# A change to a kernel

A Trainium2 kernel in raw Bass. Each change is traced through the code before it is run; then its result is given, and at the end why.

## The inputs

From the reference program:

~~~python
D_MODEL = 1024
BATCH = 1
SEQ = 512
DEPTH = 1
HEAD_DIM = 64
MIX_WIDTH = D_MODEL
ATTN_WIDTH = MIX_WIDTH // 2
ATTN_Q_HEADS = ATTN_WIDTH // HEAD_DIM
ATTN_KV_HEADS = 2
KV_WIDTH = ATTN_KV_HEADS * HEAD_DIM
WINDOW = 128
ATTN_BLOCK = 128
RWKV_WIDTH = MIX_WIDTH // 4
RWKV_HEADS = RWKV_WIDTH // HEAD_DIM
DECAY_LORA = 64
ICLR_LORA = 64
RWKV_LN_EPS = 64e-5
GLA_VAL_WIDTH = MIX_WIDTH // 4
GLA_HEADS = 4
GLA_VAL_DIM = GLA_VAL_WIDTH // GLA_HEADS
GLA_KEY_WIDTH = GLA_VAL_WIDTH // 2
GLA_KEY_DIM = GLA_KEY_WIDTH // GLA_HEADS
GLA_GATE_LORA = 16
GLA_GATE_NORMALIZER = 16.0
GLA_CHUNK = 64
IN_SPLITS = (ATTN_WIDTH, KV_WIDTH, KV_WIDTH, ATTN_WIDTH,
             3 * RWKV_WIDTH, RWKV_WIDTH,
             GLA_KEY_WIDTH, GLA_KEY_WIDTH, GLA_VAL_WIDTH, GLA_VAL_WIDTH)
IN_WIDTH = 2 * ATTN_WIDTH + 2 * KV_WIDTH + 4 * RWKV_WIDTH + 2 * GLA_KEY_WIDTH + 2 * GLA_VAL_WIDTH
NORM_EPS = 1e-6
DEPTH_2 = 2
N_META = 16
BLOCK_Q = 128
ROPE_THETA = 10000.0
RMS_EPS = 1e-6
def setup_inputs(seed=0):
    out = dict(first_inputs(seed))
    for name, value in second_inputs(seed + 1).items():
        if name != "x":
            out[name + "_2"] = value
    return out
def setup_inputs(seed=0):
    import zlib
    import numpy as np
    out = dict(_drawn_inputs(seed))
    spreads = {}
    factors = {'attn_sinks': 4.357,
     'rwkv_mu_w': 8.0,
     'rwkv_a0': 4.001,
     'rwkv_k_k': 5.165,
     'rwkv_k_a': 2.887,
     'rwkv_ln_w': 3.394,
     'rwkv_ln_b': 4.687,
     'gla_gk_b': 3.448,
     'gla_norm_w': 3.373,
     'da_lambda_q1_2': 8.0,
     'da_subln_2': 3.265,
     'dsa_norm_2': 4.327,
     'dsa_idx_k_norm_2': 5.623,
     'ffn_norm_2': 2.877,
     'ffn_conv_b_2': 2.923}
    for name, (base, spread) in spreads.items():
        noise = np.random.default_rng([zlib.crc32(name.encode()), seed]).standard_normal(out[name].shape)
        drawn = base * np.exp(spread * noise) if base else spread * noise
        out[name] = __import__('jax').numpy.asarray(drawn.astype(out[name].dtype))
    for name, factor in factors.items():
        out[name] = (out[name] * factor).astype(out[name].dtype)
    return out
~~~

## The kernel

This version passes the check below. Parts that the changes do not touch are left out, as marked.

~~~python
import math
from contextlib import ExitStack
import numpy as np
from concourse import mybir
P = 128
D = 1024
KT = D // P
T1 = 512
META = 16
T2 = T1 + META
HALF = T2 // 2
KEEP = META - 4
TK = T2 - KEEP
HALF_K = TK // 2
FFN = 2816
# ... lines 16 to 22 stand in the diff
    ("ada_b", 24), ("norm_pre", 8), ("norm_post", 8), ("mu_rkv", 6), ("mu_w", 8), ("mu_a", 8),
    ("w0", 2), ("a0", 2), ("k_k", 2), ("k_a", 2), ("r_k", 2), ("ln_w", 2), ("ln_b", 2), ("gk_b", 1),
# ... lines 25 to 33 left out
N_ADA = 16
N_GATE = 8
N_IN1 = 26
N_OUT = 8
# ... lines 38 to 40 left out
N_DOWN = 3 * KT
S_IN1 = N_ADA
S_SPLIT = S_IN1 + 1
RING1 = RING // 2
S_OUT1 = S_IN1 + N_IN1
S_DA = S_OUT1 + N_OUT
# ... lines 47 to 53 left out
N_SLOTS = S_DOWN1 + N_DOWN
def build(nc, ins, out_t):
# ... lines 56 to 62 left out
    def sb(name, shape, dt=F32):
        return ctx.enter_context(nc.sbuf_tensor(name, shape, dt))
    def sem(name):
        return ctx.enter_context(nc.semaphore(name))
    class Steps:
        def __init__(self, eng, counter):
            self.eng, self.counter, self.n = eng, counter, 0
        def did(self, ins):
            ins.then_inc(self.counter, 1)
# ... lines 72 to 96 left out
    first = ExitStack()
    ARENA = 31040
    arena = first.enter_context(nc.sbuf_tensor("arena", [P, ARENA], F32))
    ring = first.enter_context(nc.sbuf_tensor("ring", [P, RING, KT * P], F32))
    hn_raw = first.enter_context(nc.sbuf_tensor("hn_raw", [P, KT * (T2 + 1)], F32))
# ... lines 102 to 107 stand in the diff
        def take(self, *dims):
            n = int(np.prod(dims))
            v = self.base[:, self.at:self.at + n]
            self.at += n
            assert self.at <= self.size, (self.at, self.size)
            names = "abcd"[:len(dims)]
            if len(dims) == 1:
                return v
            return v.rearrange("p (" + " ".join(names) + ") -> p " + " ".join(names), **dict(zip(names[:-1], dims[:-1])))
# ... lines 117 to 119 left out
    c1 = Carve(arena, ARENA)
# ... lines 121 to 138 left out
    gz = c1.take(T1)
    low = c1.take(T1)
    glow = c1.take(T1)
# ... lines 142 to 150 left out
    loraW = c1.take(KT, P)
# ... lines 152 to 154 left out
    gate_w = c1.take(D)
    h1_tail_at = c1.at
    c1.take(4, T1)
    cg = Carve(arena[:, att_at:ARENA], ARENA - att_at)
    g_b = norm_tmp[:, 0:T1]
    g_d = cg.take(2, T1)
    g_ql = cg.take(2, T1 // 2)
    g_sq = cg.take(2, T1)
    g_cols = cg.take(16)
    g_kl = cg.take(2, T1)
    g_vt = cg.take(4, 256)
# ... lines 166 to 172 stand in the diff
    g_kd = ch.take(T1)
    g_o = ch.take(2, T1)
    cr = Carve(arena[:, front:ARENA], ARENA - front)
# ... lines 176 to 206 left out
    lvlmask = first.enter_context(nc.sbuf_tensor("lvlmask", [P, 6, 64], F32))
    glamask = first.enter_context(nc.sbuf_tensor("glamask", [P, 7, T1 // 2], U8))
    diagmask = first.enter_context(nc.sbuf_tensor("diagmask", [P, P], U8))
    gblock = first.enter_context(nc.sbuf_tensor("gblock", [P, 256], F32))
    reset64 = first.enter_context(nc.sbuf_tensor("reset64", [P, T1], F32))
    reset128 = first.enter_context(nc.sbuf_tensor("reset128", [P, T1], F32))
    first.close()
    rounded = ExitStack()
    class Overlay:
        def __init__(self):
            self.at = 0
        def take(self, name, at, dims):
            if at > self.at:
                rounded.enter_context(nc.sbuf_tensor("ahead_of_" + name, [P, at - self.at], F32))
            self.at = at + int(np.prod(dims))
            return rounded.enter_context(nc.sbuf_tensor(name, [P, *dims], F32R))
    over = Overlay()
# ... lines 224 to 230 stand in the diff
    w_hi = sb("w_hi", [P, W_RING, KT * P], F32R)
    w_lo = sb("w_lo", [P, W_RING, KT * P], F32R)
# ... lines 233 to 237 left out
    arena2 = second.enter_context(nc.sbuf_tensor("arena2", [P, ARENA2], F32))
# ... lines 239 to 276 left out
    heads_out.enter_context(nc.sbuf_tensor("ahead_of_o_lo", [P, 2 * T2], F32))
    o_lo = heads_out.enter_context(nc.sbuf_tensor("o_lo", [P, KT, T2], F32R))
    heads_out.enter_context(nc.sbuf_tensor("ahead_of_o_hi", [P, ARENA2 - 8 * 2 * T2 - 10 * T2], F32))
    o_hi = heads_out.enter_context(nc.sbuf_tensor("o_hi", [P, KT, T2], F32R))
    heads_out.close()
    third = ExitStack()
    third.enter_context(nc.sbuf_tensor("tables_again", [P, 2 * T2], F32))
# ... lines 284 to 296 left out
    w_loaded = [sem(f"w_loaded{r}") for r in range(RING)]
    hi_loaded = [sem(f"hi_loaded{r}") for r in range(W_RING)]
    lo_summed = [sem(f"lo_summed{r}") for r in range(W_RING)]
    names = """once_dve once_pe once_act r_sums r_pointwise r_inputs r_norm_pe r_norm_dve r_norm_act slot_used params_in x_in consts_in meta_in out_stored dve_step act_step
        c_in c_silu x_in_2 cond_in ada_copied ada_cols lora_in gate_in gate_used norm_sq norm_sum norm_var norm_std hn_ready shift_diff lora_scaled
        lora_done in1_evac zeroed zero_cols
        s1_scores s1_soft s1_exp s1_prob s1_trans s1_pt s1_pv s1_out v1_trans v1_tok
        g_absz g_ln g_cum g_diff tables_in g_exp g_lvl g_score g_taken g_zero g_tr g_trc g_qk g_sc g_sd g_ops g_ost g_osq g_osum g_ovar g_done
                   r_prod r_masked r_tokps r_toksb
        r_n0 r_nready r_tps r_tsb r_xps x_upd r_wps r_wsb r_wtsb r_mps r_ups r_usb r_kps r_sps r_ssb r_dps r_dsb r_yps r_ysb
# ... lines 307 to 313 stand in the diff
    block = ctx.enter_context(nc.Block())
    def bank(b, n=T1):
# ... lines 316 to 339 left out
    def ring_slot(n):
        return ring[:, n % (RING if n < S_IN1 else RING1), :]
    def ring_loaded(n):
        if n < S_IN1:
# ... lines 344 to 352 stand in the diff
        return psum[:, 4 * i + b, :]
# ... lines 354 to 358 left out
        return rmask[:, 256:320].rearrange("p (a m) -> p a m", a=1).to_broadcast([P, n, 64])
# ... lines 360 to 368 stand in the diff
    def g_half(v, lv, late):
# ... lines 370 to 381 left out
    IDX_AT = {9: (0, 4), 10: (4, 8), 11: (8, 10), 12: (10, 12), 13: (12, 14), 14: (14, 16)}
    def idx_step(g, k):
        if g not in IDX_AT:
            return None
        first, end = IDX_AT[g]
# ... lines 387 to 398 left out
    DA_UNITS = [(hd, n) for hd in range(8) for n in range(4)]
# ... lines 400 to 406 left out
    def unit_cols(hd):
        first = DA_UNITS.index((hd, 0))
        return slice(first, first + 4)
# ... lines 410 to 415 left out
        return len(DA_ITEMS) + v + 1 + sum(x <= v for x in LAST_AT)
# ... lines 417 to 426 stand in the diff
    END = (slice(META, META + T1 // 2), slice(META + T1 // 2, T2))
# ... lines 428 to 435 left out
    def tensor_block2(pe):
        mm = nc.tensor.matmul
        def slot(n):
            r, count = w_turn(n)
            pe.wait_ge(lo_summed[r], count)
            return [w.rearrange("p (k m) -> p k m", k=KT) for w in split_at(n)]
# ... lines 442 to 444 left out
        def both(g, w, x, j, k, first, last, parts=ALL):
# ... lines 446 to 451 left out
        def norm_sum(v, parts=ALL):
            pe.wait_ge(S["sq_used"], (KT - 1) * (v - 1))
# ... lines 454 to 456 left out
        def project(s0, groups, v, free, after=None, parts=ALL, between=None):
            for g in groups:
                w = slot(s0 + g)
                free(g)
                for k in range(KT):
                    if g == 0:
                        pe.wait_ge(S["hn_ready"], hn_base(v) + k + 1)
                    last = both(g, w, (hn_hi, hn_lo), k, k, k == 0, k == KT - 1, parts)
                    if k == KT - 1:
                        last.then_inc(S["slot_used"], 1)
# ... lines 467 to 697 left out
        residual(S_DAO, 0, da_o_free, first=2)
# ... lines 699 to 758 left out
        def last_sum(a):
            pe.wait_ge(S["sq_used"], (KT - 1) * 5 + a)
# ... lines 761 to 763 left out
        for a in range(2):
            o = psum[:, 2 * ((KT - 1) % 3) + a, 0:T1 // 2]
            for k in range(FT):
                if a == 0 and k % 8 == 0:
                    w.append(slot(N_SLOTS - 3 + k // 8))
# ... lines 769 to 771 left out
                if a == 1 and k == 3:
# ... lines 773 to 800 stand in the diff
            if n == S_DSA + 6:
                pool.wait_ge(S["norm_var"], 5)
# ... lines 803 to 817 stand in the diff
        if n < S_DA + W_RING:
            act.wait_ge(S["slot_used"], S_DA)
        nc.scalar.activation(split_at(n)[1], split_at(n)[0].bitcast(F32), ACT.Copy, scale=-1.0).then_inc(S["w_negated"], 1)
    def act_block2(act):
# ... lines 822 to 827 left out
        act.dma_start(cosT, ins["cosT"]).then_inc(S["rope_in"], 16)
        act.dma_start(sinT, ins["sinT"]).then_inc(S["rope_in"], 16)
        def ahead(n):
            weight_high(act, n + W_RING - 1)
        def norm_tile(v, k, gain):
            t = tokens(v)
            if v < 6:
                A(hn_hi[:, k, t], h[:, k, t], ACT.Identity, scale=gain(k)).then_inc(S["x_hi"], 1)
            if k >= 3:
                act.wait_ge(S["sq_used"], (KT - 1) * (v - 2) + k - 2)
# ... lines 838 to 854 left out
        def to_tokens(j):
            act.wait_ge(S["v_tr"], 8 + j + 1)
            A(vtok[:, 0:4, j * P:(j + 1) * P], psum[:, 6, :].rearrange("p (n m) -> p n m", n=4), ACT.Copy)
            A(vtok[0:16, 4, j * P:(j + 1) * P], psum[0:16, 7, 0:P], ACT.Copy).then_inc(S["v_tok"], 1)
# ... lines 859 to 984 left out
        act.dma_start(cosT, ins["cosT"]).then_inc(S["rope_in"], 16)
        act.dma_start(sinT, ins["sinT"]).then_inc(S["rope_in"], 16)
# ... lines 987 to 989 left out
        act.wait_ge(S["slot_used"], S_DSA + 1)
# ... lines 991 to 995 left out
        for g in range(2, N_DSA):
            ahead(S_DSA + g)
            for u in range(*IDX_AT.get(g + 1, (0, 0))):
                act.wait_ge(S["i_sc"], u + 1)
                for c in range(2):
                    if u >= 2:
                        act.wait_ge(S["i_acc"], 2 * (u - 2) + c + 1)
                    A(idx_relu(u, c), idx_bank(u, c), ACT.Relu, scale=0.125).then_inc(S["i_relu"], 1)
# ... lines 1004 to 1015 left out
        for k in range(KT - 1):
            A(h[:, k, META:T2], h[:, k, META:T2], ACT.Identity, scale=col("final_norm", k)).then_inc(S["x_hi"], 1)
        act.wait_ge(S["sq_used"], (KT - 1) * 4 + KT - 3)
        for a in range(2):
            act.wait_ge(S["res_done"], 24 + KT + a)
            A(square(6, KT - 1)[:, END[a]], h[:, KT - 1, END[a]], ACT.Square).then_inc(S["norm_sq"], 1)
            if a == 0:
                act.wait_ge(S["norm_var"], 7)
# ... lines 1024 to 1032 stand in the diff
            t = tokens(v)
            if v < 6:
                ve.wait_ge(S["x_hi"], KT * v + k + 1)
                V.scalar_tensor_tensor(out=hn_lo[:, k, t], in0=h[:, k, t], scalar=gain(k), in1=hn_hi[:, k, t].bitcast(F32),
                                       op0=ALU.mult, op1=ALU.subtract).then_inc(S["hn_ready"], 1)
            if k:
                ve.wait_ge(S["norm_sq"], KT * v + k + 1)
                if k > 1:
                    ve.wait_ge(S["sq_used"], (KT - 1) * (v - 2) + k - 1)
                V.tensor_tensor(square_sum(v)[:, t], square_sum(v)[:, t], square(v, k)[:, t], ALU.add).then_inc(S["sq_used"], 1)
        def norm_scale(v):
# ... lines 1044 to 1047 left out
            elif v == 5:
# ... lines 1049 to 1061 left out
        def rope(i, s0, g):
            ve.wait_ge(S["slot_used"], s0 + g + 2)
# ... lines 1064 to 1094 left out
        def da_attention():
# ... lines 1096 to 1132 left out
            def variance(a, b, items):
                ve.wait_ge(S["hd_sum"], items)
                first = esum[:, 2 * a:2 * b:2]
# ... lines 1136 to 1140 left out
            def scale(hd):
# ... lines 1142 to 1147 left out
            def low(j):
# ... lines 1149 to 1180 left out
        def dsa_attention():
            def soft(v):
# ... lines 1183 to 1186 left out
                if p is None:
                    V.tensor_tensor_reduce(out=halves(dsa_prob(v, 0)), in0=psum[:, 2 * (v % 2):2 * (v % 2) + 2, 0:HALF], in1=halves(sel[:, 3, :]),
                                           scale=-0.125, scalar=BIG, op0=ALU.add, op1=ALU.min, accum_out=stat[:, v % 4, 0:1]).then_inc(S["a_max"], 2)
# ... lines 1190 to 1270 left out
                    V.tensor_tensor(c, u_c[:, (g - 1) % 4, t], c, ALU.mult).then_inc(S["prod_done"], 1)
# ... lines 1272 to 1389 left out
        def last_residual(a):
            ve.wait_ge(S["slot_used"], N_SLOTS - 2 + a)
            V.tensor_tensor(h[:, last, END[a]], h[:, last, END[a]], psum[:, 2 * (last % 3) + a, 0:T1 // 2], ALU.add).then_inc(S["res_done"], 1)
        def last_squares(a):
            ve.wait_ge(S["norm_sq"], KT * 7 + a)
            ve.wait_ge(S["sq_used"], last * 4 + last - 1)
            V.tensor_tensor(square_sum(6)[:, END[a]], square_sum(6)[:, END[a]], square(6, last)[:, END[a]], ALU.add).then_inc(S["sq_used"], 1)
# ... lines 1397 to 1399 left out
        def last_inverse(a):
            ve.wait_ge(S["norm_std"], 7 + a)
            V.reciprocal(rs[:, END[a]], rs[:, END[a]]).then_inc(S["final_done"], 1)
        def final(a, tiles):
            ve.wait_ge(S["final_done"], a * (KT + 1) + 1)
            for k in tiles:
                if k < KT - 1:
                    ve.wait_ge(S["x_hi"], KT * 6 + k + 1)
                    V.tensor_tensor(h[:, k, END[a]], h[:, k, END[a]], rs[:, END[a]], ALU.mult).then_inc(S["final_done"], 1)
                else:
                    V.scalar_tensor_tensor(out=h[:, k, END[a]], in0=h[:, k, END[a]], scalar=col("final_norm", k), in1=rs[:, END[a]],
                                           op0=ALU.mult, op1=ALU.mult).then_inc(S["final_done"], 1)
# ... lines 1412 to 1422 left out
    def _(sp):
        sp.dma_start(c_col, ins["c_col"]).then_inc(S["c_in"], 16)
        for k, half in ((0, "x_in"), (4, "x_in_2")):
            sp.dma_start(h[:, k:k + 4, META:T2], ins["xT"][:, k:k + 4, :]).then_inc(S[half], 16)
        for r in range(RING):
# ... lines 1428 to 1464 stand in the diff
                m = 4 * ((i - 8) % 2 if i < 10 else (i - 10) % 4) + r
                dst = (qi_sb if i < 10 else qs if i < 14 else kz)[:, m // 2, :]
                for half, src in enumerate((rope_t(i, 0), rope_t(i, 3))):
                    at = 64 * (m % 2) + 32 * half
                    sp.dma_start(dst[at:at + 32], src[32 * r:32 * r + 32, :]).then_inc(scattered[i % 2], 16)
        for i in range(8, 18):
            dsa_scatter(i)
        def store(a, k, end):
            sp.wait_ge(S["final_done"], (KT + 1) * a + 1 + end)
            sp.dma_start(out_t[:, k:end, END[a].start - META:END[a].stop - META], h[:, k:end, END[a]]).then_inc(S["out_stored"], 16)
# ... lines 1475 to 1477 left out
        sp.wait_ge(S["out_stored"], 16 * 6)
    @block.tensor
    def _(pe):
        mm = nc.tensor.matmul
        def slot(n):
# ... lines 1483 to 1489 stand in the diff
            mm(out, w[0][:, k, :], x_lo, start=False, stop=False)
            return mm(out, w[1][:, k, :], x_hi, start=False, stop=stop)
# ... lines 1492 to 1504 left out
        for q in range(4):
            for m in range(4 * q, 4 * q + 4):
                pe.wait_ge(w_loaded[m % RING], 16 * (m // RING + 1))
# ... lines 1508 to 1511 left out
            last.then_inc(S["slot_used"], 4)
# ... lines 1513 to 1522 left out
        def in1(item, g, between=None):
            w = split_slot(S_IN1 + g)
            free_bank(item)
            for k in range(KT):
                if g == 1:
                    pe.wait_ge(S["hn_ready"], KT + k + 1)
                last = three(in_bank(item), w, k, h1_hi(k), h1_lo(k), k == 0, k == KT - 1)
                if k == KT - 1:
                    last.then_inc(S["slot_used"], 1)
# ... lines 1532 to 1673 left out
        for lv in range(1, 8):
# ... lines 1675 to 1753 left out
        for lv in range(6):
# ... lines 1755 to 1825 left out
        for g in range(N_OUT):
            w = split_slot(S_OUT1 + g)
            for j, k in enumerate(MIX_ORDER):
                if g == 0:
                    pe.wait_ge(S["hn_ready"], 2 * KT + j + 1)
                last = three(bank(OUT_BANKS[g]), w, k, mix_hi(k), mix_lo(k), j == 0, j == KT - 1)
            last.then_inc(S["slot_used"], 1)
        pe.wait_ge(S["y_sum"], KT - 1)
# ... lines 1834 to 1836 left out
    def _(pool):
        g = nc.gpsimd
        g.memset(zb[:, :, 0:1], 0.0).then_inc(S["zeroed"], 1)
        def g_distance(lv):
            n = T1 // (2 << lv)
            e, b = g_e(lv), g_b.rearrange("p (n w) -> p n w", w=2 << lv)
# ... lines 1843 to 1860 stand in the diff
                    pool.wait_ge(S["r_masked"], 4 * i + 4)
                else:
                    pool.wait_ge(S["r_tps"], 2 * (lv - 2) + i + 1)
                    if lv == 2:
# ... lines 1865 to 1870 stand in the diff
        A = nc.scalar.activation
# ... lines 1872 to 1881 left out
        for q in range(4):
            act.wait_ge(S["slot_used"], 4 * q + 4)
            A(ada_row[:, q, :], psum[:, 2 + q, :], ACT.Copy).then_inc(S["ada_copied"], 1)
# ... lines 1885 to 1892 stand in the diff
            elif item == 0:
                act.wait_ge(S["lora_done"], 1)
            elif item < 13:
                act.wait_ge(S["lora_done"], 2 + item - 8)
            else:
                act.wait_ge(S["slot_used"], S_IN1 + item - 5 + 1)
            return in_bank(item)
        def evac(dst, item, func=ACT.Copy, part=slice(0, P), **kw):
# ... lines 1901 to 1907 stand in the diff
        evac(low[64:P, :], 0, part=slice(64, P)).then_inc(done, 1)
        ahead(1)
        take(1)
        evac(glow, 1).then_inc(done, 1)
# ... lines 1912 to 1928 left out
        evac(gz, 12, ACT.Identity, bias=col("gk_b")).then_inc(done, 1)
# ... lines 1930 to 1938 left out
        A(v1tok, psum[:, 7, 0:512].rearrange("p (a b) -> p a b", a=4), ACT.Copy).then_inc(S["v1_tok"], 1)
# ... lines 1940 to 1948 left out
        def s1_copy(u):
# ... lines 1950 to 1952 left out
            if u >= 2:
                act.wait_ge(S["s1_pv"], u - 1)
            A(pt1[:, u % 2, 0:w], psum[:, 6, 0:w], ACT.Copy).then_inc(S["s1_pt"], 1)
        LATE = ([(zb[:, j, 1:T1 + 1], 1.0) for j in range(6)] + [(gq, 32.0 ** -0.5), (gk, 1.0)] + [(gv[:, j, :], 1.0) for j in range(2)]
                + [(rgate[:, j, :], 1.0) for j in range(2)] + [(ggate[:, j, :], 1.0) for j in range(2)])
        def late(j):
# ... lines 1959 to 1961 left out
            evac(dst, ALONE + j, scale=f).then_inc(done, 1)
        def g_power(lv):
            act.wait_ge(S["g_diff"], lv + 1)
            A(g_e(lv), g_e(lv), ACT.Exp, scale=1.0 / 16).then_inc(S["g_exp"], 1)
# ... lines 1966 to 1969 left out
        for u in range(16):
            while 8 * taken + 7 <= 7 * u + 6 and taken < 14:
                late(taken)
                taken += 1
# ... lines 1974 to 1981 stand in the diff
        act.wait_ge(S["g_cum"], 2)
        A(g_d[:, 1, :], g_d[:, 1, :], ACT.Exp, scale=1.0 / 16).then_inc(S["g_exp"], 1)
        A(g_d[:, 0, :], g_b, ACT.Exp, scale=1.0 / 16).then_inc(S["g_exp"], 1)
        for j in range(2):
            act.wait_ge(S["g_tr"], j + 1)
# ... lines 1987 to 1994 stand in the diff
        for i in range(2):
            last = A(r_sq[:, i, :], zk[:, i, :], ACT.Square, scale=col("k_k", i))
        last.then_inc(S["r_pointwise"], 1)
        A(r_dec, sg, ACT.Copy, scale=-math.exp(-0.5)).then_inc(S["r_pointwise"], 1)
        act.wait_ge(S["r_inputs"], 1)
        A(r_e[:, E_DOWN], r_b, ACT.Exp, scale=-1.0)
        A(r_e[:, E_UP], r_b, ACT.Exp).then_inc(S["r_pointwise"], 1)
        for i in range(2):
            last = A(r_bon[:, i, :], asig[:, i, :], ACT.Identity, scale=col("k_a", i), bias=small[:, 40 + i:41 + i])
# ... lines 2004 to 2010 left out
        for c in range(4):
            act.wait_ge(S["g_ops"], c + 1)
            A(g_o[:, 0:2, c * P:(c + 1) * P], psum[:, c % 2, 0:2 * P].rearrange("p (j t) -> p j t", j=2), ACT.Copy).then_inc(S["g_ost"], 1)
# ... lines 2014 to 2019 left out
        def r_tokens(k):
            act.wait_ge(S["r_tokps"], k + 1)
            m = 2 * TURNS[k]
            A(r_tok[:, m:m + 2, :, :], psum[:, 4 * (k % 2) + 3, :].rearrange("p (u q m) -> p u q m", u=2, q=4), ACT.Copy).then_inc(S["r_toksb"], 1)
        def r_copy(dst, i, b, **kw):
            return A(items(dst, i), r_bank(i, b).rearrange("p (u m) -> p u m", u=8), ACT.Copy, **kw)
        for lv in range(6):
# ... lines 2027 to 2035 left out
        for i in range(2):
            act.wait_ge(S["r_wps"], 2 + 2 * i + 2)
            r_copy(r_wt, i, 1, scale=-1.0).then_inc(S["r_wsb"], 1)
            act.wait_ge(S["r_ups"], i + 1)
            r_copy(r_ub, i, 3).then_inc(S["r_usb"], 1)
        def out_high(k):
            A(mix_hi(k), mix[:, k, :], ACT.Copy).then_inc(S["x_hi"], 1)
        for i in range(2):
            act.wait_ge(S["r_yps"], i + 1)
            A(sg[:, i, :], r_bank(i, 2), ACT.Copy).then_inc(S["r_ysb"], 1)
        act.wait_ge(S["s1_out"], 16)
# ... lines 2047 to 2059 left out
        for i in range(2):
            act.wait_ge(S["r_done"], i + 1)
# ... lines 2062 to 2069 stand in the diff
        A(y1(N_OUT - 1), bank(OUT_BANKS[N_OUT - 1]), ACT.Copy)
        for n in range(S_DA, S_DA + W_RING - 1):
            weight_high(act, n)
# ... lines 2073 to 2076 left out
    def _(ve):
# ... lines 2078 to 2090 left out
        for q in range(4):
# ... lines 2092 to 2095 left out
            for j in range(2):
                V.tensor_scalar(h1[:, k + j, 1:T1 + 1], h1[:, k + j, 1:T1 + 1], small[:, 8 + k + j:9 + k + j], ada[:, 4 * q + j:4 * q + j + 1],
                                ALU.mult, ALU.add).then_inc(S["hn_ready"], 1)
            if q:
                ve.wait_ge(S["hn_ready"], k)
                for j in (k - 2, k - 1):
                    V.tensor_tensor(zb_d(j), h1[:, j, 0:T1], h1[:, j, 1:T1 + 1], ALU.subtract).then_inc(S["shift_diff"], 1)
        ve.wait_ge(S["hn_ready"], KT)
        for k in range(KT - 2, KT):
            V.tensor_tensor(zb_d(k), h1[:, k, 0:T1], h1[:, k, 1:T1 + 1], ALU.subtract).then_inc(S["shift_diff"], 1)
        ve.wait_ge(S["lora_in"], 16)
# ... lines 2107 to 2119 stand in the diff
            st.link(V.tensor_tensor(dmix, zb[:, j, 0:T1], zb[:, j, 1:T1 + 1], ALU.subtract))
            st.link(V.scalar_tensor_tensor(out=zb[:, j, 1:T1 + 1], in0=dmix, scalar=col("mu_rkv", j), in1=zb[:, j, 1:T1 + 1],
                                           op0=ALU.mult, op1=ALU.add))
        def gate_sum(j):
            ve.wait_ge(S["c_silu"], 2)
            ve.wait_ge(S["gate_in"], 16 * (j + 1))
            if j:
# ... lines 2127 to 2141 stand in the diff
            w = 256 if n else P
            o = 24 + 8 * (u % 2)
# ... lines 2144 to 2146 left out
            for s in range(2):
                st.did(V.tensor_tensor_reduce(out=p1[:, u % 2, s, 0:w], in0=psum[:, 2 * (u % 2) + s, 0:w],
                                              in1=alibi[:, g + 4 * s, 256 - w:256], scale=0.125, scalar=-BIG, op0=ALU.add, op1=ALU.max,
# ... lines 2150 to 2153 left out
            V.tensor_tensor(small[:, o + 6:o + 8], sinks, small[:, o:o + 2], ALU.subtract)
# ... lines 2155 to 2164 left out
        def s1_gate(u):
            n, g = divmod(u, 4)
            t = slice(n * P, (n + 1) * P)
# ... lines 2168 to 2179 stand in the diff
                s1_gate(u - 1)
            if 2 <= u < 8:
                token_mix(u - 2)
            elif u >= 8:
                gate_sum(u - 8)
            if u == 3:
                ve.wait_ge(S["consts_in"], 16 * 9)
                V.tensor_tensor_scan(g_b, reset128[:, :], gz, 0.0, ALU.mult, ALU.add).then_inc(S["g_cum"], 1)
        s1_gate(15)
        ve.wait_ge(S["in1_evac"], ITEMS)
        ve.wait_ge(S["s1_out"], 16)
        ve.wait_ge(S["s1_pv"], 16)
        ve.wait_ge(S["g_cum"], 1)
# ... lines 2193 to 2199 stand in the diff
            if lv == 0:
                ve.wait_ge(S["g_zero"], 1)
# ... lines 2202 to 2217 left out
        def g_state():
# ... lines 2219 to 2221 left out
            st.settle()
            st.link(V.scalar_tensor_tensor(out=g_s[:, 1, :], in0=g_s[:, 0, :], scalar=g_d[:, 0, 2 * P - 1:2 * P], in1=g_s[:, 1, :], op0=ALU.mult, op1=ALU.add))
# ... lines 2224 to 2233 stand in the diff
        g_state()
        g_level(2)
# ... lines 2236 to 2247 left out
        V.tensor_tensor(r_dec, r_b, r_dec, ALU.subtract).then_inc(S["r_inputs"], 1)
# ... lines 2249 to 2306 left out
        for lv in range(1, 5):
# ... lines 2308 to 2339 left out
        def out_low(j):
            k = MIX_ORDER[j]
            ve.wait_ge(S["x_hi"], KT + j + 1)
            V.tensor_tensor(mix_lo(k), mix[:, k, :], mix_hi(k).bitcast(F32), ALU.subtract).then_inc(S["hn_ready"], 1)
# ... lines 2344 to 2365 left out
        def add_squares(g):
            ve.wait_ge(S["norm_sq"], KT + g + 1)
# ... lines 2368 to 2378 stand in the diff
        ve.wait_ge(S["gate_used"], N_GATE)
# ... lines 2380 to 2386 stand in the diff
def _groups(w):
# ... lines 2388 to 2403 left out
def _layout(a):
# ... lines 2405 to 2412 left out
    lora1 = np.concatenate([one["rwkv_w1"], one["rwkv_a1"]], axis=1)
# ... lines 2414 to 2437 left out
    weights = np.concatenate(streams, axis=0)
# ... lines 2439 to 2508 left out
def kernel(**inputs):
# ... lines 2510 to 2516 stand in the diff
    r = run_bass_kernel_spmd(nc, [arrays], core_ids=[0])
    got = r.results[0]["out_t"]
    return np.ascontiguousarray(got.transpose(2, 1, 0).reshape(1, T1, D))
~~~

## The check

Each version is built for the chip and then run in the instruction-level simulator with its race detector on. The run must end, and the outputs must be finite and agree with the reference within bounds. A version can fail by a data race, a semaphore race, a deadlock, NaN or inf, wrong values, a read of memory that it has not written, or a refusal by the build. The simulator fills memory that was never written with NaN and refuses most reads of bytes that still belong to an earlier tile. The race detector takes semaphore waits and drains, with what follows from them, as order. Queue order serves between TensorE's matmuls and transposes, except in the row-tile case below; on another engine it does not order a compute instruction's write after an earlier compute instruction's read, whatever the distance. It also counts as data races, when nothing orders them, two engines on one PSUM bank and 32-partition quadrant, reads included; two matmuls from different row tiles of one tiling mode into one bank and quadrant; and two Pool instructions in which different Q7 cores both read or both write the same 16 partitions, the cores being counted from each operand's start partition. A wait on an engine's compute instruction covers its earlier compute instructions. Most reads of SBUF or PSUM bytes last written under another tensor's name are refused, padding included.

## Change 1, to the kernel above

~~~diff
--- before.py
+++ after.py
@@ -16,7 +16,6 @@
 FT = FFN // P
 RING = 8
 W_RING = 4
-SPLIT = 2
 BIG = 1e30
 LAMBDA_INIT = 0.8 - 0.6 * math.exp(0.0)
 COLUMNS = [
@@ -102,6 +101,7 @@
     hn1 = hn_raw[:, 0:KT * T2].rearrange("p (k t) -> p k t", k=KT)
     h1 = hn_raw[:, 0:KT * (T1 + 1)].rearrange("p (k t) -> p k t", k=KT)
     norm_tmp = first.enter_context(nc.sbuf_tensor("norm_tmp", [P, T2], F32))
+    g_es = first.enter_context(nc.sbuf_tensor("g_es", [P, 4, T1], F32))
     class Carve:
         def __init__(self, base, size):
             self.base, self.size, self.at = base, size, 0
@@ -166,7 +166,6 @@
     g_kt = cg.take(4, P)
     g_s = cg.take(3, 256)
     g_qe = cg.take(T1)
-    g_es = cg.take(2, T1)
     g_end = att_at - front + cg.at
     ch = Carve(hn_raw, KT * (T2 + 1))
     g_at = ch.take(4, T1)
@@ -224,7 +223,7 @@
     mix_r = over.take("mix_r", mix_at, (KT, T1))
     mix_hi_r = over.take("mix_hi_r", front + r_tok_at, (KT, T1))
     h1_tail_r = over.take("h1_tail_r", h1_tail_at, (4, T1))
-    ring_r = over.take("ring_r", ARENA + RING1 * KT * P, (RING1, KT * P))
+    ring_r = over.take("ring_r", ARENA, (RING, KT * P))
     h1_r = over.take("h1_r", ARENA + RING * KT * P, (KT, T1 + 1))
     rounded.close()
     ARENA2 = 29376
@@ -307,7 +306,7 @@
                 r_done x1_done
             rope_in rope_read rope_done v_ch v_tr v_tok a_sc a_max a_exp a_prob a_tr a_pt a_pv a_o
             hd_sq hd_sum hd_var hd_std hd_tr o_last_tr o_last_hi o_last hd_done res_done u_evac conv_done silu_done a_ready
-            w_hi_done w_split_d w_negated sq_used x_hi o_hi o_split prod_done a_hi_done final_done y_sum
+            w_negated sq_used x_hi o_hi o_split prod_done a_hi_done final_done y_sum
                     i_sc i_relu i_acc sel_done sel_spread q_last""".split()
     scattered = [sem(f"scattered{i}") for i in range(2)]
     S = {n: sem(n) for n in names}
@@ -344,9 +343,9 @@
             return w_loaded[n % RING], 16 * (n // RING + 1)
         return w_loaded[n % RING1], 16 * (S_IN1 // RING + (n - S_IN1) // RING1 + 1)
     def ring_hi(n):
-        return ring_r[:, n % SPLIT, :]
+        return ring_r[:, n % RING1, :]
     def ring_lo(n):
-        return ring_r[:, SPLIT + n % SPLIT, :]
+        return ring_r[:, RING1 + n % RING1, :]
     MIX_ORDER = (0, 1, 2, 3, 6, 7, 4, 5)
     OUT_BANKS = (2, 6, 1, 5, 3, 7, 0, 4)
     def r_bank(i, b):
@@ -360,9 +359,10 @@
     def r_last(i, c):
         return 2 + 2 * (c - 1) + i + 1
     def g_e(lv):
-        return (low, glow, gz, g_es[:, 0, :], g_es[:, 1, :], low, glow)[lv]
+        return (low, glow, gz)[lv] if lv < 3 else g_es[:, lv - 3, :]
     def y1(g):
         return y1_buf[:, g, :]
+    DISTANCES = 16
     G_STATE_AT = ((7, 0), (7, 256), (4, 0))
     def g_o_sq(j):
         return g_sq[:, j, :]
@@ -417,10 +417,8 @@
     HIGH_UNITS = {(None, 1): (0, 4), **{(p, 3): (p, p + 1) for p in range(4, 7)}}
     def hn_base(v):
         return KT * (v + 1)
-    def split_of(n):
-        return S["w_split_d"], n - S_SPLIT + 1
     def w_turn(n):
-        return (n - S_DA) % W_RING, 16 * ((n - S_DA) // W_RING + 1)
+        return n % W_RING, 16 * ((n - S_SPLIT) // W_RING + 1)
     def split_at(n):
         r = w_turn(n)[0]
         return w_hi[:, r, :], w_lo[:, r, :]
@@ -773,28 +771,32 @@
                     last_sum(0)
             last.then_inc(S["slot_used"], 1)
         last_sum(1)
+    def high_load(pool, n):
+        if n >= N_SLOTS:
+            return
+        if n < S_DA:
+            pool.wait_ge(S["slot_used"], n - RING + 1 if n < S_IN1 + RING1 else n - RING1 + 1)
+            nc.gpsimd.dma_start(ring_hi(n), ins["weights"][n]).then_inc(hi_loaded[w_turn(n)[0]], 16)
+            return
+        if n >= S_DA + W_RING:
+            pool.wait_ge(S["slot_used"], n - W_RING + 1)
+        nc.gpsimd.dma_start(split_at(n)[0], ins["weights"][n]).then_inc(hi_loaded[w_turn(n)[0]], 16)
+    def low_sum(pool, n):
+        if n >= N_SLOTS:
+            return
+        pool.wait_ge(S["w_negated"], n - S_SPLIT + 1)
+        if n < S_DA:
+            nc.gpsimd.dma_start(ring_lo(n), ins["weights"][n], accum_op=ALU.add).then_inc(lo_summed[w_turn(n)[0]], 16)
+        else:
+            nc.gpsimd.dma_start(split_at(n)[1], ins["weights"][n], accum_op=ALU.add).then_inc(lo_summed[w_turn(n)[0]], 16)
     def pool_block2(pool):
         g = nc.gpsimd
-        def high_load(n):
-            if n >= N_SLOTS:
-                return
-            if n >= S_DA + W_RING:
-                pool.wait_ge(S["slot_used"], n - W_RING + 1)
-            g.dma_start(split_at(n)[0], ins["weights"][n]).then_inc(hi_loaded[w_turn(n)[0]], 16)
-        def low_sum(n):
-            if n >= N_SLOTS:
-                return
-            pool.wait_ge(S["w_negated"], n - S_DA + 1)
-            g.dma_start(split_at(n)[1], ins["weights"][n], accum_op=ALU.add).then_inc(lo_summed[w_turn(n)[0]], 16)
         def output_rests(base):
             for k in range(KT):
                 pool.wait_ge(S["o_hi"], base + k + 1)
                 g.tensor_tensor(o_lo[:, k, :], oT[:, k, :], o_hi[:, k, :].bitcast(F32), ALU.subtract).then_inc(S["o_split"], 1)
-        pool.wait_ge(S["hn_ready"], 3 * KT)
-        for n in range(S_DA, S_DA + W_RING):
-            high_load(n)
         for n in range(S_DA, S_DA + W_RING - 1):
-            low_sum(n)
+            low_sum(pool, n)
         pool.wait_ge(S["norm_var"], 3)
         g.memset(da_qlast, 0.0).then_inc(S["zeroed"], 1)
         for n in range(S_DA, N_SLOTS):
@@ -803,15 +805,17 @@
                 g.memset(qlast, 0.0).then_inc(S["zeroed"], 1)
             if n == S_DSAO:
                 output_rests(8)
-            low_sum(n + W_RING - 1)
-            high_load(n + W_RING)
+            high_load(pool, n + W_RING)
+            low_sum(pool, n + W_RING - 1)
     def weight_high(act, n):
         if n >= N_SLOTS:
             return
         if n < S_DA:
-            act.wait_ge(S["slot_used"], n - SPLIT + 1 if n >= S_SPLIT + SPLIT else S_IN1)
-            act.wait_ge(*ring_loaded(n))
-            nc.scalar.activation(ring_hi(n), ring_slot(n), ACT.Copy).then_inc(S["w_hi_done"], 1)
+            r, count = w_turn(n)
+            act.wait_ge(hi_loaded[r], count)
+            if n < S_SPLIT + RING1:
+                act.wait_ge(S["slot_used"], S_IN1)
+            nc.scalar.activation(ring_lo(n), ring_hi(n).bitcast(F32), ACT.Copy, scale=-1.0).then_inc(S["w_negated"], 1)
             return
         r, count = w_turn(n)
         act.wait_ge(hi_loaded[r], count)
@@ -1024,9 +1028,6 @@
                 A(rs[:, END[0]], rs[:, END[0]], ACT.Sqrt).then_inc(S["norm_std"], 1)
         act.wait_ge(S["norm_var"], 8)
         A(rs[:, END[1]], rs[:, END[1]], ACT.Sqrt).then_inc(S["norm_std"], 1)
-    def weight_low(ve, n):
-        ve.wait_ge(S["w_hi_done"], n - S_SPLIT + 1)
-        nc.vector.tensor_tensor(ring_lo(n), ring_slot(n), ring_hi(n).bitcast(F32), ALU.subtract).then_inc(S["w_split_d"], 1)
     def vector_block2(ve, st):
         V = nc.vector
         def norm_tile(v, k, gain):
@@ -1428,37 +1429,28 @@
             if r == 4:
                 sp.dma_start(cols[:, :], ins["columns"]).then_inc(S["params_in"], 16)
             sp.dma_start(ring[:, r, :], ins["weights"][r]).then_inc(w_loaded[r], 16)
-        def refill(n):
-            if n < S_IN1 + RING1:
-                sp.wait_ge(S["slot_used"], n - RING + 1)
-            elif n < S_SPLIT + RING1:
-                sp.wait_ge(S["slot_used"], n - RING1 + 1)
-            else:
-                sp.wait_ge(*split_of(n - RING1))
+        for n in range(RING, S_IN1 + 1):
+            sp.wait_ge(S["slot_used"], n - RING + 1)
             sp.dma_start(ring_slot(n), ins["weights"][n]).then_inc(ring_loaded(n)[0], 16)
-        for n in range(RING, S_IN1):
-            refill(n)
-        sp.dma_start(loraW, ins["lora1"]).then_inc(S["lora_in"], 16)
-        for n in range(S_IN1, S_IN1 + 6):
-            refill(n)
+            if n == S_IN1 - 1:
+                sp.dma_start(loraW, ins["lora1"]).then_inc(S["lora_in"], 16)
+        sp.wait_ge(S["slot_used"], S_IN1)
         sp.dma_start(lora2, ins["lora2"]).then_inc(S["c_in"], 16)
         sp.dma_start(cond, ins["cond"]).then_inc(S["cond_in"], 16)
         sp.dma_start(ident[:, :], ins["ident"]).then_inc(S["tables_in"], 16)
         sp.dma_start(alibi, ins["alibi"]).then_inc(S["tables_in"], 16)
-        for n in range(S_IN1 + 6, S_IN1 + 10):
-            refill(n)
+        sp.wait_ge(S["slot_used"], S_IN1 + 5)
         sp.dma_start(h[:, :, 0:META], ins["metaT"]).then_inc(S["meta_in"], 16)
         for dst, name in ((bones, "bones"), (causalf[:, :], "causalf"), (rmask[:, :], "rmask"),
                           (lvlmask[:, :, :], "lvlmask"), (glamask[:, :, :], "glamask"), (diagmask[:, :], "diagmask"), (gblock[:, :], "gblock"),
                           (reset64[:, :], "reset64"), (reset128[:, :], "reset128")):
             sp.dma_start(dst, ins[name]).then_inc(S["consts_in"], 16)
-        for n in range(S_IN1 + 10, S_DA):
-            refill(n)
-            j = n - S_IN1 - 20
-            if 0 <= j < N_GATE:
-                if j:
-                    sp.wait_ge(S["gate_used"], j)
-                sp.dma_start(gate_w, ins["gate_w"][j]).then_inc(S["gate_in"], 16)
+        for j in range(N_GATE):
+            if j:
+                sp.wait_ge(S["gate_used"], j)
+            else:
+                sp.wait_ge(S["slot_used"], S_IN1 + 12)
+            sp.dma_start(gate_w, ins["gate_w"][j]).then_inc(S["gate_in"], 16)
         def dsa_scatter(i):
             sp.wait_ge(S["rope_done"], i + 1)
             for r in range(4):
@@ -1483,7 +1475,8 @@
             pe.wait_ge(*ring_loaded(n))
             return ring_slot(n).rearrange("p (k m) -> p k m", k=KT)
         def split_slot(n):
-            pe.wait_ge(*split_of(n))
+            r, count = w_turn(n)
+            pe.wait_ge(lo_summed[r], count)
             return [w(n).rearrange("p (k m) -> p k m", k=KT) for w in (ring_hi, ring_lo)]
         def three(out, w, k, x_hi, x_lo, start, stop):
             mm(out, w[0][:, k, :], x_hi, start=start, stop=False)
@@ -1843,18 +1836,24 @@
             edge = b[:, :, (1 << lv) - 1:1 << lv].to_broadcast([P, n, 1 << lv])
             g.tensor_tensor(g_half(e, lv, 1), b[:, :, 1 << lv:2 << lv], edge, ALU.subtract)
             g.tensor_tensor(g_half(e, lv, 0), edge, b[:, :, 0:1 << lv], ALU.subtract).then_inc(S["g_diff"], 1)
-        pool.wait_ge(S["g_cum"], 1)
-        pool.wait_ge(S["lora_done"], 6)
-        for lv in range(3):
-            g_distance(lv)
-        pool.wait_ge(S["slot_used"], S_IN1 + N_IN1)
+        def next_slot(n):
+            if n + RING1 < S_DA:
+                high_load(pool, n + RING1)
+            if n + RING1 - 1 < S_DA:
+                low_sum(pool, n + RING1 - 1)
+        for n in range(S_SPLIT, S_SPLIT + RING1 - 1):
+            high_load(pool, n)
+        for n in range(S_SPLIT, S_SPLIT + RING1 - 2):
+            low_sum(pool, n)
+        for n in range(S_IN1, S_OUT1):
+            next_slot(n)
+            lv = n - S_IN1 - DISTANCES
+            if lv == 0:
+                pool.wait_ge(S["g_cum"], 1)
+                pool.wait_ge(S["lora_done"], 6)
+            if 0 <= lv < 7:
+                g_distance(lv)
         g.memset(g_at, 0.0).then_inc(S["g_zero"], 1)
-        pool.wait_ge(S["s1_out"], 16)
-        pool.wait_ge(S["s1_pv"], 16)
-        for lv in range(3, 7):
-            if lv >= 5:
-                pool.wait_ge(S["g_lvl"], lv - 4)
-            g_distance(lv)
         for lv in range(1, 6):
             for i in range(2):
                 if lv == 1:
@@ -1865,6 +1864,11 @@
                         pool.wait_ge(S["x_upd"], i + 1)
                 g.tensor_tensor(items(r_n[:, lv % 2], i), items(r_pr, i)[:, :, 0, :], lvlmask[:, lv:lv + 1, :].to_broadcast([P, 8, 64]),
                                 ALU.mult).then_inc(S["r_nready"], 1)
+        pool.wait_ge(S["hn_ready"], 3 * KT)
+        for n in range(S_DA, S_DA + W_RING):
+            high_load(pool, n)
+        for n in range(S_OUT1, S_DA):
+            next_slot(n)
         pool_block2(pool)
     @block.scalar
     def _(act):
@@ -1885,8 +1889,8 @@
         for k in range(KT):
             act.wait_ge(S["hn_ready"], k + 1)
             A(h1_hi(k), h1[:, k, 1:T1 + 1], ACT.Copy).then_inc(S["x_hi"], 1)
-        weight_high(act, S_SPLIT)
-        weight_high(act, S_SPLIT + 1)
+        for n in range(S_SPLIT, S_SPLIT + RING1 - 1):
+            weight_high(act, n)
         def take(item):
             if item < 8 and item != 0:
                 act.wait_ge(S["slot_used"], S_IN1 + item + 1)
@@ -1901,7 +1905,7 @@
             return A(dst, in_bank(item)[part], func, **kw)
         def ahead(g):
             act.wait_ge(S["slot_used"], S_IN1 + g + 1)
-            weight_high(act, S_IN1 + g + SPLIT)
+            weight_high(act, S_IN1 + g + RING1 - 1)
         done = S["in1_evac"]
         take(0)
         evac(low[0:64, :], 0, ACT.Tanh, slice(0, 64))
@@ -1974,8 +1978,8 @@
             s1_copy(u)
             if u + 1 < 16:
                 s1_exp(u + 1)
-            if 8 <= u < 11:
-                g_power(u - 8)
+            if 9 <= u < 16:
+                g_power(u - 9)
         while taken < 14:
             late(taken)
             taken += 1
@@ -1987,8 +1991,6 @@
             A(g_vt[:, :, j * P:(j + 1) * P], psum[:, 4 + j, 0:512].rearrange("p (c m) -> p c m", c=4), ACT.Copy).then_inc(S["g_trc"], 1)
         act.wait_ge(S["g_tr"], 3)
         A(g_kt[:, 0:3, :], psum[:, 6, 0:384].rearrange("p (c m) -> p c m", c=3), ACT.Copy).then_inc(S["g_trc"], 1)
-        for lv in range(3, 7):
-            g_power(lv)
         zk = zb[:, 2:4, 1:T1 + 1]
         for i in range(2):
             A(r_kk[:, i, :], zk[:, i, :], ACT.Copy, scale=col("k_k", i))
@@ -2062,8 +2064,8 @@
             out_high(4 + i)
         for g in range(N_OUT):
             act.wait_ge(S["slot_used"], S_OUT1 + g + 1)
-            if g + SPLIT < N_OUT:
-                weight_high(act, S_OUT1 + g + SPLIT)
+            if g + RING1 - 1 < N_OUT:
+                weight_high(act, S_OUT1 + g + RING1 - 1)
             if g < N_OUT - 1:
                 A(y1(g), bank(OUT_BANKS[g]), ACT.Copy)
             A(hn1[:, g, 0:T1], bank(OUT_BANKS[g]), ACT.Square).then_inc(S["norm_sq"], 1)
@@ -2107,13 +2109,11 @@
         for k in range(KT):
             V.tensor_scalar(loraW[:, k, 0:64], loraW[:, k, 0:64], col("mu_w", k), None, ALU.mult)
             V.tensor_scalar(loraW[:, k, 64:P], loraW[:, k, 64:P], col("mu_a", k), None, ALU.mult).then_inc(S["lora_scaled"], 1)
-        weight_low(ve, S_SPLIT)
         ve.wait_ge(S["slot_used"], S_SPLIT)
         ve.wait_ge(S["shift_diff"], KT)
         for k in range(KT):
             ve.wait_ge(S["x_hi"], k + 1)
             V.tensor_tensor(h1_lo(k), h1[:, k, 1:T1 + 1], h1_hi(k).bitcast(F32), ALU.subtract).then_inc(S["hn_ready"], 1)
-        weight_low(ve, S_SPLIT + 1)
         ve.wait_ge(S["zeroed"], 1)
         def token_mix(j):
             ve.wait_ge(S["in1_evac"], ALONE + 1 + j)
@@ -2127,15 +2127,10 @@
                 ve.wait_ge(S["gate_used"], j)
             V.tensor_tensor_reduce(out=gate_w, in0=gate_w, in1=cond, scale=1.0, scalar=0.0,
                                    op0=ALU.mult, op1=ALU.add, accum_out=ada[:, N_ADA + j:N_ADA + j + 1]).then_inc(S["gate_used"], 1)
-        for g in range(1, 8):
-            weight_low(ve, S_IN1 + g + SPLIT)
         ve.wait_ge(S["in1_evac"], 13)
         V.scalar_tensor_tensor(out=norm_tmp[:, 0:T1], in0=gz, scalar=-1.0, in1=gz, op0=ALU.mult, op1=ALU.min).then_inc(S["g_absz"], 1)
-        weight_low(ve, S_IN1 + 8 + SPLIT)
         ve.wait_ge(S["g_ln"], 1)
         st.link(V.scalar_tensor_tensor(out=gz, in0=gz, scalar=0.0, in1=norm_tmp[:, 0:T1], op0=ALU.min, op1=ALU.subtract))
-        for g in range(9, 12):
-            weight_low(ve, S_IN1 + g + SPLIT)
         ve.wait_ge(S["tables_in"], 32)
         def s1_max(u):
             n, g = divmod(u, 4)
@@ -2168,12 +2163,8 @@
             ve.wait_ge(S["s1_pv"], u + 1)
             V.tensor_tensor(mix[:, g, t], psum[:, 7, 0:P], agate[:, g, t], ALU.mult).then_inc(S["s1_out"], 1)
         s1_max(0)
-        split = 0
         for u in range(16):
             s1_normalise(u)
-            while 8 * split + 7 <= 7 * u + 6 and split < 14:
-                weight_low(ve, S_IN1 + 12 + split + SPLIT)
-                split += 1
             if u + 1 < 16:
                 s1_max(u + 1)
             if u >= 1:
@@ -2193,7 +2184,7 @@
         b128 = g_b.rearrange("p (n w) -> p n w", w=P)
         V.tensor_tensor(g_d[:, 1, :].rearrange("p (n w) -> p n w", w=P), b128[:, :, P - 1:P].to_broadcast([P, 4, P]), b128, ALU.subtract).then_inc(S["g_cum"], 1)
         def g_level(lv):
-            ve.wait_ge(S["g_exp"], lv + 1 if lv < 3 else lv + 3)
+            ve.wait_ge(S["g_exp"], lv + 1)
             V.tensor_tensor(g_ql[:, lv % 2, :].rearrange("p (n w) -> p n w", w=1 << lv), g_half(gq, lv, 1), g_half(g_e(lv), lv, 1), ALU.mult)
             V.tensor_tensor(g_kl[:, lv % 2, :], gk, g_e(lv), ALU.mult).then_inc(S["g_lvl"], 1)
         def g_take(lv):
@@ -2224,10 +2215,10 @@
             V.scalar_tensor_tensor(out=g_s[:, 2, :], in0=g_s[:, 1, :], scalar=g_d[:, 0, 3 * P - 1:3 * P], in1=g_s[:, 2, :],
                                    op0=ALU.mult, op1=ALU.add).then_inc(S["g_sc"], 1)
         g_level(0)
-        ve.wait_ge(S["g_exp"], 4)
+        ve.wait_ge(S["g_exp"], 8)
         V.tensor_tensor(g_kd, gk, g_d[:, 1, :], ALU.mult).then_inc(S["g_qk"], 1)
         g_level(1)
-        ve.wait_ge(S["g_exp"], 5)
+        ve.wait_ge(S["g_exp"], 9)
         V.tensor_tensor(g_qe, gq, g_d[:, 0, :], ALU.mult).then_inc(S["g_qk"], 1)
         V.tensor_scalar(small[:, 40:42], col("k_a", 0, 2), -1.0, 1.0, ALU.mult, ALU.add)
         g_take(0)
@@ -2368,11 +2359,8 @@
             if g > 1:
                 ve.wait_ge(S["y_sum"], g - 1)
             V.tensor_tensor(hn1[:, 0, 0:T1], hn1[:, 0, 0:T1], hn1[:, g, 0:T1], ALU.add).then_inc(S["y_sum"], 1)
-        for g in range(N_OUT - SPLIT):
-            if g > 1:
-                add_squares(g - 1)
-            weight_low(ve, S_OUT1 + g + SPLIT)
-        add_squares(N_OUT - SPLIT - 1)
+        for g in range(1, 6):
+            add_squares(g)
         V.tensor_copy(identb[:, :], ident[:, :])
         V.tensor_scalar(causalb[:, :], causalf[:, :], -1.0, None, ALU.mult)
         V.tensor_copy(eye16b[0:16, :].rearrange("p (a m) -> p a m", a=8), ident[0:16, 0:16].rearrange("p (a m) -> p a m", a=1).to_broadcast([16, 8, 16]))
@@ -2380,7 +2368,7 @@
         st.link(V.tensor_tensor(ada[:, 16:24], ada[:, 16:24], col("ada_b", 16, 8), ALU.add))
         st.link(V.tensor_tensor(small[:, 16:24], ada[:, 16:24], col("norm_post", 0, 8), ALU.mult))
         V.tensor_tensor(stat2[:, 0:2], col("lam_q", 0, 2), col("lam_k", 0, 2), ALU.mult).then_inc(S["once_dve"], 1)
-        for g in range(N_OUT - SPLIT, N_OUT):
+        for g in range(6, N_OUT):
             add_squares(g)
         vector_block2(ve, st)
     ctx.close()
@@ -2510,7 +2498,7 @@
     import concourse.bacc as bacc
     from concourse.bass_utils import run_bass_kernel_spmd
     arrays = {f"in_{k}": np.ascontiguousarray(v) for k, v in _layout(inputs).items()}
-    nc = bacc.Bacc("TRN2", target_bir_lowering=False, num_devices=1)
+    nc = bacc.Bacc("TRN2", target_bir_lowering=False, num_devices=1, dynamic_dma_scratch_size=8192)
     ins = {k[3:]: nc.dram_tensor(k, v.shape, mybir.dt.from_np(v.dtype), kind="ExternalInput").ap() for k, v in arrays.items()}
     out_t = nc.dram_tensor("out_t", (P, KT, T1), mybir.dt.float32, kind="ExternalOutput").ap()
     build(nc, ins, out_t)
~~~

### Trace

1. The hunks in diff order, facts only.
   - `SPLIT` goes.
   - `g_es` becomes its own `[P, 4, T1]` tensor and leaves `cg`.
   - `ring_r` now starts at `ARENA` with 8 slots.
   - `w_hi_done` and `w_split_d` go.
   - `ring_hi` takes slots 0 to 3 and `ring_lo` slots 4 to 7.
   - `g_e(3..6)` go to `g_es`, and `DISTANCES = 16` is new.
   - `w_turn` now counts from `S_SPLIT`.
   - `high_load` and `low_sum` become shared by both phases. In `pool_block2` the prologue moves out and the pair is swapped.
   - `weight_high` now negates, and `weight_low` goes.
   - SP loads only up to slot 16, then constants and gates.
   - `split_slot` waits on `lo_summed`.
   - Pool gets `next_slot`, earlier distances, and loads 50..53 before `next_slot(42..49)`.
   - ACT lookahead becomes `RING1 - 1`, and `g_power` runs at u = 9..15.
   - DVE loses its splits, and the `g_exp` counts change.
   - The DMA scratch becomes 8192 bytes.

2. Constants: `S_IN1` = 16, `S_SPLIT` = 17, `S_OUT1` = 42, `S_DA` = 50, `RING1` = `W_RING` = 4. Space: `g_es` adds 4·512·4 = 8192 bytes per partition. The visible first-phase tensors are 31040 + 8192 + 4232 + 528 + 2048 + 384 + 448 + 32 + 256 + 1024 = 48184 words, or 192736 bytes. Tensors held in `ctx` are partly left out, so no total can be formed. The argument 8192 would give back 8192 bytes if the scratch was the 16 KiB the Trainium skill's SBUF page gives. The two changes balance.

3. Overlay. `ring_r` at `ARENA` takes 8·1024 words, and `h1_r` at `ARENA + RING * KT * P` follows exactly. Does `ring_r` clobber raw `ring` data still in use? Slot 17 goes into ring slot 1, last held by ADA weight 9. `high_load(17)` waits `slot_used` 17-8+1 = 10. Slots 18 and 19 wait 11 and 12, covering weights 10 and 11. Slot 20 goes into slot 0, where raw weight 16 sits, and waits 20-4+1 = 17. Closed. `ring_lo(17..20)` lies on slots 5, 6, 7, 4, and `if n < S_SPLIT + RING1` waits `slot_used` 16. `ring_lo(21)` follows `hi_loaded` of 21, whose DMA waited for 18, so weight 17 is used. Closed.

4. Legality and names. A float32r destination casts, which the Trainium skill's DMA page gives to GpSimd DMAs, as it does accumulation. The new DMAs are issued from `nc.gpsimd`. `ring_hi` is written and read through `ring_r`, as is `ring_lo`. Weight 16 is loaded and read through `ring`. Values: hi is rounded, lo = -hi, then the accumulate gives w - hi. This closes.

5. Lookahead counts. ACT first negates 17, 18, 19, then `ahead(1)` gives 20. The old chain began with 17, 18 and `ahead(1)` gave 19, so the whole chain shifts by one. The output loop with g = 0 gives 42 + 0 + 3 = 45, and g = 4 gives 49. Pool issues high 17..19 and low 17..18. `next_slot(16)` then issues high 20 and low 19. `next_slot(41)` issues high 45 and low 44. `next_slot(42)` issues high 46 and low 45, and the last are high 49 at n = 45 and low 49 at n = 46. No slot is missed.

6. Can Pool deadlock over the distances? At n = 32 Pool has already issued low 35, then waits for `g_cum` 1, produced by DVE at u = 3. At u = 3 ACT's `late` loop is near item 2, so the slots needed are near 30. At the far end `next_slot(38)` needs low 41, `w_negated` 25. ACT gives it in `ahead(22)`, `late(10)`: 87 <= 7u+6 at u = 12. `g_power(6)` waits at u = 15. No cycle is seen in the printed lines, though the PE interleave is left out.

7. GLA data. The four `g_es` slots serve levels 3..6 once each, so the removed `g_lvl` wait guarded only the reuse of `low` and `glow`. `g_exp` runs 1..7 for the levels, 8 for `g_d[:, 1]`, 9 for `g_d[:, 0]`, and DVE waits for `lv + 1`, 8 and 9. `g_at` lies on `hn_raw`, and its old wait for `slot_used` 42 is gone. `high_load(45)` in `next_slot(41)` waits 45-4+1 = 42 just before. Closed.

8. Are the shared semaphores raised in turn order? `return n % W_RING, 16 * ((n - S_SPLIT) // W_RING + 1)` gives each residue one running count. For r = 2 the loads are 18, 22, ..., 42 (7 loads, 112), then 46 (count 128), then 50 (count 144). For r = 1 they are 17, ..., 41, 45 (128), 49 (144), 53 (160 by the formula's own count: (53-17)//4 + 1 = 10, so 160).

9. Step 8's r = 1 row needs its small counts corrected: 17 gives 16, 41 gives 7·16 = 112, 45 gives 8·16 = 128, 49 gives 144, 53 gives 160. For r = 2, 50 gives (33//4 + 1)·16 = 144. The counts suppose issue in order of n.

10. The issue order on Pool is otherwise. After the `r_nready` loop comes `pool.wait_ge(S["hn_ready"], 3 * KT)`, then `for n in range(S_DA, S_DA + W_RING): high_load(pool, n)`, and only then `for n in range(S_OUT1, S_DA): next_slot(n)`. So 50, 51, 52, 53 go out before 46, 47, 48, 49. These raise `hi_loaded[2], [3], [0], [1]`, the same semaphores.

11. Value by value for r = 2: 112 after weight 42, then DMA 50 raises it to 128. ACT at g = 1 of the output loop runs `weight_high(act, 46)`, which does `act.wait_ge(hi_loaded[2], 128)`. That wait can be met wholly by DMA 50, into `w_hi`, while DMA 46, into `ring_r` slot 2, is unfinished. Does another wait order it? ACT has waited `slot_used` 44, and DMA 46 waits `slot_used` 43. That only permits the issue and says nothing of landing. For n >= 21 no other wait stands before `ring_hi(46)` is read. Not closed.

12. The increments of 50 and 46 are also mutually unordered, since Pool waits on neither completion before issuing the next. The Trainium skill's DMA page warns that two DMAs in flight on one semaphore let one's engine completions fill the other's count. The same happens with 51/47, 52/48 and 53/49. Can `lo_summed` suffer likewise? Low sums are issued 45..49 and then 50.. in order, so their turns match.

13. Do the waits for 50 itself hold? It waits 144, which needs both 46 and 50, so that one is sound. The hang question: 46..49 need only `slot_used` 43..46 from PE, whose sums 42..44 were already issued, so the run proceeds. Values in a timed run may come out right, since DMA 46 can land during a matmul group.

14. Weighing. Space, overlay, lookahead and GLA counts close. The certain fault, in program order on every schedule, is that the wait for weights 46..49 on `hi_loaded[r]` can be met by the increments of 50..53. The unordered read of `ring_hi(46)` is its consequence, a data race behind the semaphore race. The forecast is a semaphore race on `hi_loaded`.

Verdict before the run: it fails with a semaphore race (chance of passing: 5 in 100).

### Result

The version failed with a semaphore race.

~~~text
SemaphoreRace: Pool (I-14096) increments semaphore 109:hi_loaded1 from 128 to 144 and is not ordered after Activation (I-15390)'s wait for it >= 128, which can be met by Pool (I-14066) (incremented it to 128) and also by this update: on hardware the wait may pass after either.
~~~

## Trying a fix

Step 10 found the issue order. I-14066 is DMA 45 (128), I-14096 likely DMA 53 (to 144), and I-15390 ACT's wait for weight 45, a pair one turn before step 12's. Swapping the loops puts 53 behind `low_sum(pool, 45)`, whose `w_negated` wait follows ACT's.

~~~diff
--- before.py
+++ after.py
@@ -1866,8 +1866,8 @@
                                 ALU.mult).then_inc(S["r_nready"], 1)
         pool.wait_ge(S["hn_ready"], 3 * KT)
+        for n in range(S_OUT1, S_DA):
+            next_slot(n)
         for n in range(S_DA, S_DA + W_RING):
             high_load(pool, n)
-        for n in range(S_OUT1, S_DA):
-            next_slot(n)
         pool_block2(pool)
     @block.scalar
~~~

Each `hi_loaded` now rises in order of n. Before load n + 4, Pool has issued low sum n + 2 or later, behind ACT's wait for n; 50..53 follow low sum 49. No count or space changes. Low sum 49 needs `slot_used` 47 on ACT, reached with low sum 46 already issued, so no cycle forms. The remaining risk is a fault that the race hid, in the second phase or the left-out lines. Chance of passing: 80 in 100.

The patched version passed the check.

The run confirms that the reported race is gone and that no other fault shows in the build or the simulator; the patched version was not run on a chip. The patch cures the fault. It gives up having loads 50 to 53 in flight during the first output groups: they now follow the issue of low sum 49. Separate load semaphores for the second phase would also keep these increments apart, if enough semaphores are left for them; untested.

## Why change 1 failed

Pool issues load 53 before `low_sum(pool, 45)`. In program order load 45 takes `hi_loaded[1]` to 128 and load 53 is the next to raise it, so I-14096 is load 53, and its increments can fill ACT's count for weight 45 before load 45 has landed. The rule for DMAs that share a semaphore: an increment that a `>=` wait did not count must be ordered after that wait or after the increments it counted. The Trainium skill's DMA page agrees, since engine completions of two DMAs in flight on one semaphore can fill one another's count. Before the change `hi_loaded` served only weights from `S_DA` on, in order of n. A chip could negate stale weights; not run.

The trace in hindsight. The forecast was right. Steps 10 and 11 decided it: the issue order, then 46 against 50 on `hi_loaded[2]`, a real instance. The pair reported was missed: step 12 lists "53/49" and step 14 "weights 46..49", so weight 45 is missing from the affected waits, which are 45 to 49. Step 9 is false: "needs its small counts corrected"; step 8's 128, 144 and 160 were already right and are repeated unchanged. Step 13 counts one sum too few: load 49 needs `slot_used` 46, and so also low sum 45, which `next_slot(42)` issues before it; its conclusion holds. Step 6 rested on left-out lines for the PE interleave and the link from `late(10)` to `ahead(22)`. The patched version, which differs only in this order, settles that doubt and the space question for the simulator and the build.

To carry over. When DMAs of two phases share semaphores by index modulo the ring, check that Pool issues them in the order the wait counts assume, and that each later load's increment is ordered after the consumer's wait for the previous load on that semaphore, or after the increments that this wait counts.
